# A change to a kernel

A Trainium2 kernel in raw Bass. Each change is traced through the code before it is run; then its result is given, and at the end why.

## The inputs

From the reference program:

~~~python
D_MODEL = 1024
BATCH = 1
SEQ = 1024
DEPTH = 2
DEC_BATCH = 1
DEC_SEQ = 64
PAST_LEN = 256
CHUNK = 64
N_MIXERS = 2
N_LRU_LAYERS = (DEPTH + 1) // 2
N_RWKV_LAYERS = DEPTH // 2
LRU_WIDTH = D_MODEL
LRU_BLOCKS = 8
LRU_BLOCK_DIM = LRU_WIDTH // LRU_BLOCKS
LRU_CONV = 4
LRU_C = 8.0
RWKV_HEAD = 64
RWKV_HEADS = D_MODEL // RWKV_HEAD
DECAY_LORA = 64
AAA_LORA = 64
GATE_LORA = 128
D_FF = 3 * D_MODEL
FFN_CONV = 3
RMS_EPS = 1e-6
GN_EPS = 64e-5
kernel_name = 'hybrid_rglru_rwkv7_convffn_stream_step'
~~~

The reference program's inputs, by name, type and shape:

~~~text
x_prompt: float32 [1, 1024, 1024]
x_sample: float32 [1, 64, 1024]
state_lru_conv: float32 [1, 1, 3, 1024]
state_lru_h: float32 [1, 1, 1024]
state_rwkv_shift: float32 [1, 1, 1024]
state_rwkv_wkv: float32 [1, 1, 16, 64, 64]
state_ffn_conv: float32 [2, 1, 2, 6144]
norm_mix: float32 [2, 1024]
norm_ffn: float32 [2, 1024]
norm_final: float32 [1024]
lru_w_x: float32 [1, 1024, 1024]
lru_b_x: float32 [1, 1024]
lru_w_y: float32 [1, 1024, 1024]
lru_b_y: float32 [1, 1024]
lru_conv_w: float32 [1, 4, 1024]
lru_conv_b: float32 [1, 1024]
lru_ga_w: float32 [1, 8, 128, 128]
lru_ga_b: float32 [1, 8, 128]
lru_gx_w: float32 [1, 8, 128, 128]
lru_gx_b: float32 [1, 8, 128]
lru_lambda: float32 [1, 1024]
lru_w_out: float32 [1, 1024, 1024]
lru_b_out: float32 [1, 1024]
rw_mu: float32 [1, 6, 1024]
rw_w_r: float32 [1, 1024, 1024]
rw_w_k: float32 [1, 1024, 1024]
rw_w_v: float32 [1, 1024, 1024]
rw_w_o: float32 [1, 1024, 1024]
rw_w0: float32 [1, 1024]
rw_w1: float32 [1, 1024, 64]
rw_w2: float32 [1, 64, 1024]
rw_a0: float32 [1, 1024]
rw_a1: float32 [1, 1024, 64]
rw_a2: float32 [1, 64, 1024]
rw_g1: float32 [1, 1024, 128]
rw_g2: float32 [1, 128, 1024]
rw_k_k: float32 [1, 1024]
rw_k_a: float32 [1, 1024]
rw_r_k: float32 [1, 16, 64]
rw_ln_w: float32 [1, 1024]
rw_ln_b: float32 [1, 1024]
ffn_w_up: float32 [2, 1024, 6144]
ffn_conv_w: float32 [2, 3, 6144]
ffn_conv_b: float32 [2, 6144]
ffn_w_down: float32 [2, 3072, 1024]
~~~

## The kernel

This version passes the check below. Parts that the changes do not touch are left out, as marked.

~~~python
from contextlib import ExitStack
import numpy as np
import concourse.bass as bass
from concourse import mybir
ALU = mybir.AluOpType
ACT = mybir.ActivationFunctionType
F32 = mybir.dt.float32
F32R = mybir.dt.float32r
P = 128
D = 1024
KT = D // P
SEQ, DEC = 1024, 64
# ... lines 13 to 20 left out
CHUNK = 64
NCH = (SEQ + DEC) // CHUNK
PACK = NCH * CHUNK
SUMW = PACK // 4
HEADS = 2
# ... lines 26 to 28 left out
BATCHES = [(0, 6), (6, 12), (12, 17)]
NB = len(BATCHES)
JOBS = KT * NB
BW = 6 * CHUNK
# ... lines 33 to 48 left out
C_ONES, C_BD, C_MG = 0, 128, 256
C_LV = 384
# ... lines 51 to 58 left out
    def at(self, name, n):
        unit = 16 if name.startswith("dma_") else 1
        n += name in PRIMED
        assert n > 0, name
        per = self.per.get(name, 0) if self.turn is not None else 0
        return self.sems[name], self.turn * (unit * per) + unit * n if per else unit * n
    def next(self, name, k=1):
        self.n[name] = self.n.get(name, 0) + k
        return self.at(name, self.n[name])
    def own(self):
        return self.at(self.latest, self.n[self.latest])
    def made(self, name, n=None):
        self.n[name] = self.n.get(name, 0) + 1 if n is None else n
        self.latest = name
        return self.sems[name], 16 if name.startswith("dma_") else 1
# ... lines 74 to 93 left out
M_PROJ = M_N2 + 1
M_OUT = M_PROJ + 2 + 6 * KT
# ... lines 96 to 99 left out
def lows(name, rows):
    both = (rows - ALONE) // 2
    return both + ALONE if name == "h_lo1" else both
# ... lines 103 to 111 left out
def build(nc, io):
    ctx = ExitStack()
    with ctx:
        base = -(-nc.sbuf_base // 64) * 64
        def at(name, shape, offset, dt=F32):
            return nc.alloc_sbuf_tensor_at(name, [P] + shape, dt, offset=base + offset)
# ... lines 118 to 138 left out
        CO = at("CO", [C_LV], o); o += C_LV * 4
# ... lines 140 to 149 left out
        assert o + base <= nc.sbuf_usable_end, (o + base, nc.sbuf_usable_end)
        o = h_at
        AR = at("AR", [NCH, 2, CHUNK], o); o += NCH * 512
        G = at("G", [NCH, HEADS, 3 * CHUNK], o); o += NCH * 1536
        MT = at("MT", [NCH, CHUNK], o); o += PACK * 4
        UV = at("UV", [NCH, HEADS, CHUNK], o); o += NCH * 512
        RA = at("RA", [NCH, 2, CHUNK], o); o += NCH * 512
        W = at("W", [6, CHUNK], o); o += BW * 4
        RT = at("RT", [6, CHUNK], o); o += BW * 4
        PT = at("PT", [6, CHUNK], o); o += BW * 4
        M = at("M", [6, CHUNK], o); o += BW * 4
        B = at("B", [6, CHUNK], o); o += BW * 4
        NN = at("NN", [2, 6, CHUNK], o); o += 2 * BW * 4
        NI = at("NI", [6, CHUNK], o); o += BW * 4
        assert o <= p_at
# ... lines 165 to 170 left out
        assert o <= t_at
# ... lines 172 to 178 left out
        X2 = at("X2", [PACK], o); o += PACK * 4
        X3 = at("X3", [PACK], o); o += PACK * 4
        assert o <= w_at
# ... lines 182 to 185 left out
        SCAN = at("SCAN", [BW], o); o += BW * 4
# ... lines 187 to 190 left out
        assert o <= c_at, (o, c_at)
        PS = ctx.enter_context(nc.psum_tensor("PS", [P, 8, 512], F32))
        ACC = [PS[:, 0:3, 0:CW], PS[:, 3:6, 0:CW]]
        PAIR = PS[:, 3:5, :].rearrange("p b c -> p (b c)")
        def sum_parts(m):
            spare = 3 * (m % 2) + 2
            return [(PS[:, spare, CW:CW + COLS - 1024], 1024, COLS), (PS[:, 6, :], 0, 512), (PS[:, 7, :], 512, 1024)]
        names = """raw_in dma_w0 dma_w1 dma_vec dma_const dma_x0 dma_x1 dma_x2 dma_x3 dma_x4 dma_x5 dma_x6 dma_x7 dma_gw0 dma_gw1 dma_fp0 dma_fp1 dma_fs0 dma_fs1
            dma_spill0 dma_spill1 dma_spill2 dma_lr0 dma_lr1 dma_lr2 dma_lr3 dma_lr4 dma_in0 dma_in1 dma_in2 dma_pq0 dma_pq1 dma_pq2 dma_pair dma_sin dma_const2 dma_state
            dma_m0 dma_m1 dma_m2 dma_load0 dma_load1 dma_load2 dma_load3
            dma_y0 dma_y1 dma_st
            w_hi w_lo acc_ready taken0 taken1 pads vprep absv hist kept tap conv gelu squared primed summed normed root_ln rstd y_dve
            h_full h_hi h_lo h_lo1 h_used mixhalf hf p_full p_hi p_lo tan root post
            lora lora_hi lora_lo lr_sig mu_w sh_hi sh_lo mu_part m_clear
            k_kk k_sq s_kk k_max k_ln k_rn k_scan k_ones k_ez2 k_ez1 k_arr k_ar k_ka k_k2 k_prep k_kn k_bk1 k_b k_bk k_bkh k_eye k_n1 k_ra0
            s_bon k_bonus k_tv k_vt k_g k_gm k_tb k_bkt k_l0 k_nm k_nti k_nsq k_bx k_lm k_bm k_mb k_mc k_mtc k_om
            k_ra k_rae k_w k_we k_sae k_rp k_rt k_pp k_q k_ch k_s k_y k_ys
            s_mean k_cent k_csq s_var k_gln k_grs k_pn k_pt k_padd k_out""".split()
        sems = {n: ctx.enter_context(nc.semaphore(n)) for n in names}
        def vec(name, k):
            c = VAT[name] + k
            return V[:, c:c + 1]
        ONES, MG = CO[:, 0:P], CO[:, C_MG:C_MG + P]
        HALF = [slice(0, CHUNK), slice(CHUNK, P)]
# ... lines 215 to 244 left out
        def _(sp):
# ... lines 246 to 257 left out
            sp.dma_start(CO[:, :], io["consts"][:, 0:C_LV]).then_inc(*t.made("dma_const"))
# ... lines 259 to 313 left out
            for name in ("h_lo", "h_lo1"):
                sp.wait_ge(*t.at(name, lows(name, 6 * KT)))
            sp.wait_ge(*t.at("dma_spill0", 6))
            for b in range(NB):
                for tile, j in ((KK, 4), (LW, 0), (AA, 1), (RR, 3)):
                    load(b, 0, tile, j, f"dma_in{b}")
            sp.wait_ge(*t.at("acc_ready", M_OUT - 1))
# ... lines 321 to 327 left out
            sp.wait_ge(*t.at("acc_ready", M_OUT))
            weight(W_OUT)
            weight(W_OUT + 1)
            for b, count in enumerate(SPILLS):
                sp.wait_ge(*t.at(f"dma_spill{b}", count))
            def result(k):
# ... lines 334 to 339 stand in the diff
                    sp.wait_ge(*t.at("k_g", 8 * (job + 2)))
                    sp.wait_ge(*t.at("k_bonus", job + 2))
                    for tile, j in ((LW, 0), (KK, 4), (AA, 1), (RR, 3), (VV, 5)):
                        load(b, f, tile, j, f"dma_in{b}")
                if 0 <= job < JOBS:
                    f, b = divmod(job, NB)
# ... lines 346 to 348 left out
                    if b == NB - 1:
                        sp.dma_start(SIN[:, :], io["wkv"][f]).then_inc(*t.made("dma_sin"))
                if job == JOBS - 1:
                    sp.wait_ge(*t.at("m_clear", 1))
                    for b in range(NB):
                        sp.wait_ge(*t.at(f"dma_m{b}", KT - 1))
                    for k in range(4):
                        result(k)
# ... lines 357 to 362 stand in the diff
                        sp.wait_ge(*t.next("k_s", NCH))
                        for q in range(2):
                            dst = io["wkv_out"][q][f]
                            sp.dma_start(dst, SE[q][:, :]).then_inc(*t.made("dma_state"))
            for job in range(-1, JOBS - 2):
# ... lines 368 to 379 stand in the diff
            ffn(1, W_FFN2, KT + 2 * FT)
            for cols in (WIDE, LAST):
                for k in range(KT):
                    sp.wait_ge(*t.next("y_dve"))
# ... lines 384 to 388 left out
        def _(act):
# ... lines 390 to 394 left out
            def w_hi(n, ready):
# ... lines 396 to 400 left out
                run(WH[n % 2][:, :, :], RAW[n % 2][:, :, :], ACT.Copy, "w_hi")
# ... lines 402 to 405 left out
            def norm(m, source, n=None, weights=None):
# ... lines 407 to 415 left out
                run(DV[:, 13, 0:1], CO[:, 0:1], ACT.Ln, "primed")
# ... lines 417 to 422 left out
            def scaled_hi(k, name):
                run(HH[:, k, :], X[:, k, :], ACT.Copy, "h_hi", scale=vec(name, k))
            def inverse_root(m, out):
# ... lines 426 to 430 left out
                run(out[:, 0:1024], PS[:, 6:8, :].rearrange("p b c -> p (b c)"), ACT.Ln, "root_ln", bias=RMS_EPS, scale=1.0 / D, own=False)
                run(out, out, ACT.Exp, "rstd", scale=-0.5)
            def h_hi(k, source="h_full", row=None):
                if source:
                    act.wait_ge(*t.next(source))
                run(HH[:, k, :], T[:, 4 + k % 4 if row is None else row, 0:COLS], ACT.Copy, "h_hi")
# ... lines 437 to 441 left out
            def p_hi(slot, src):
                act.wait_ge(*t.next("p_full"))
                run(PH[:, slot, :], src, ACT.Copy, "p_hi")
# ... lines 445 to 467 left out
            for k in range(KT):
                if k == 3:
                    evacuate(m, row3(T[:, 0, PAD:ROW]), ACT.Copy)
# ... lines 471 to 475 left out
            run(DV[:, 13, 0:1], CO[:, 0:1], ACT.Ln, "primed")
            evacuate(m + 1, row3(LS[0]), ACT.Copy)
# ... lines 478 to 561 left out
            assert (m, n) == (M_N2, W_PROJ)
            plus = added(m - KT)
            def added_and_shift(k):
                if k in (1, 3):
                    act.wait_ge(*t.next("mu_w"))
                    run(TR[:, 6 + k // 2, 0:D], T[:, k // 2, 0:D], ACT.Copy, "sh_hi")
# ... lines 568 to 572 left out
            def mix_half():
                nonlocal halves
                if halves < len(MIXES) * KT:
                    j, k = MIXES[halves // KT], halves % KT
                    name = "h_lo1" if k % 2 else "h_lo"
                    before = lows(name, 3 * KT + halves - k)
# ... lines 579 to 581 left out
                    elif k == 0:
                        for name in ("h_lo", "h_lo1"):
                            act.wait_ge(*t.at(name, lows(name, 3 * KT + halves)))
                    elif k >= 6:
                        act.wait_ge(*t.at(name, before + 1))
                    run(T[:, mix_row(halves), 0:COLS], HF[:, k, PAD:ROW], ACT.Copy, "mixhalf", scale=DV[:, j, k:k + 1])
                    halves += 1
            def mix_hi(m, k):
                nonlocal mixed
                if k < KT - 1:
                    act.wait_ge(*t.next("h_used"))
# ... lines 593 to 598 left out
            for k in range(KT):
                act.wait_ge(*t.at("hf", 2 * k + 3))
                run(HS[:, k, :], HF[:, k, PAD - 2:ROW], ACT.Copy, "h_hi")
# ... lines 602 to 608 left out
            half_acc = lambda h: ACC[m % 2][HALF[h]]
            run(row3(lora)[HALF[0]], half_acc(0), ACT.Tanh, "lora")
            run(row3(lora)[HALF[1]], half_acc(1), ACT.Copy, f"taken{m % 2}", n=m // 2 + 1)
            mix_hi(m + 1, KT - 1)
            evacuate(m + 1, row3(lora_g), ACT.Sigmoid)
            run(TR[:, 0, 0:COLS], lora, ACT.Copy, "lora_hi")
            w_hi(n + 1, m + 2)
            for name in ("h_lo", "h_lo1"):
                act.wait_ge(*t.at(name, lows(name, 3 * KT) + 3))
            run(TR[:, 2, 0:COLS], lora_g, ACT.Copy, "lora_hi")
            m, n = m + 2, n + 2
            spills = 2
            def spill(m, j, f, func, bias=0.0):
                nonlocal spills
                b = spills % 3
                row = SR[:, 0:COLS] if b == 2 else HF[:, 4, 0:COLS] if spills > 26 and b == 0 else T[:, 6 + b, 0:COLS]
                if spills >= 5:
                    act.wait_ge(*t.at(f"dma_spill{b}", (spills - 2) // 3))
                evacuate(m, row3(row), func, bias=bias)
                if t.latest:
                    act.wait_ge(*t.own())
                act.dma_start(scr[j, f], row).then_inc(*t.made(f"dma_spill{b}"))
                t.latest = f"taken{m % 2}"
                spills += 1
            spill(m, 3, 0, ACT.Copy)
# ... lines 634 to 656 left out
            for f in range(KT):
                spill(m, 2, f, ACT.Copy)
# ... lines 659 to 661 left out
            w_hi(n, m)
            n += 1
            for j in range(3, 6):
                for f in range(j == 3, KT):
# ... lines 666 to 677 stand in the diff
                    m += 1
# ... lines 679 to 685 stand in the diff
                    act.wait_ge(*t.next(f"dma_load{k % 4}", 2))
                    h_hi(k, None)
            def interval(job):
                has_s, has_l, has_n = 0 <= job < JOBS, 0 <= job + 1 < JOBS, job >= 1
                has_p, has_k = 0 <= job + 2 < JOBS, job + 3 < JOBS
                a, z = BATCHES[job % NB]
                la, lz = BATCHES[(job + 1) % NB]
                pb = (job + 2) % NB
                pa, pz = BATCHES[pb]
                lo, hi = pa * CHUNK, pz * CHUNK
                kf, kb = divmod(job + 3, NB)
                klo, khi = BATCHES[kb][0] * CHUNK, BATCHES[kb][1] * CHUNK
                pf, nf = (job + 2) // NB, (job - 1) // NB
                na, nz = BATCHES[(job - 1) % NB]
                q1 = Q1[:, na * CHUNK:nz * CHUNK]
                q, inv = job + 2, job + 1
                def bank(n, chunks_, half=slice(0, P)):
                    return PS[half, n, 0:chunks_ * CHUNK].rearrange("p (n c) -> p n c", c=CHUNK)
                def pair(n, s, half=slice(0, P)):
                    return PAIR[half, 0:n * P].rearrange("p (n s c) -> p n s c", s=2, c=CHUNK)[:, :, s, :]
                def turned(k):
                    if has_l:
                        act.wait_ge(*t.at("k_mb", MB_ALL * inv + (4 * k if k < LEVELS - 1 else MB_ALL)))
                        run(MT[:, la:lz, :], bank(5, lz - la), ACT.Copy, "k_mtc", own=False)
                def scaled_key():
                    if has_k and job > -3:
                        act.wait_ge(*t.next(f"dma_in{kb}", 10 if kb == NB - 1 else 5))
                        run(X1[:, klo:khi], KK[:, klo:khi], ACT.Copy, "k_kk", scale=PP[:, kf, 0:1], own=False)
                def key_square():
                    if has_k and job > -3:
                        act.wait_ge(*t.at("k_kk", job + 4))
                        run(X2[:, klo:khi], X1[:, klo:khi], ACT.Square, "k_sq", own=False)
                def turned_removal():
                    if has_l:
                        act.wait_ge(*t.at("k_nm", inv + 1))
                        run(RA[:, la:lz, 0, :], pair(lz - la, 1), ACT.Copy, "k_ra0", own=False)
                def spread_out():
                    if has_l:
                        act.wait_ge(*t.next("k_ra", 2))
                        run(RA[:, la:lz, 1, :], bank(7, lz - la), ACT.Copy, "k_rae", own=False)
                def norm_ln():
                    if has_k:
                        act.wait_ge(*t.next("k_max"))
                        run(X2[:, klo:khi], X2[:, klo:khi], ACT.Ln, "k_ln", scale=float(2 ** LNS), own=False)
                def norm_exp():
# ... lines 731 to 736 stand in the diff
                        for h in range(HEADS):
                            run(UV[HALF[h], a:z, h, :], pair(z - a, 1, HALF[h]), ACT.Copy, "k_sae", own=False)
                def solved_keys():
                    if has_s:
                        act.wait_ge(*t.at("k_w", 2 * job + 2))
                        run(W[:, 0:z - a, :], pair(z - a, 0), ACT.Copy, "k_we", own=False)
                def decay_in():
                    if has_p:
                        act.wait_ge(*t.next("k_scan"))
                        run(Z2[:, pa:pz, 1:], chunks(Z1[:, lo:hi]), ACT.Exp, "k_ez2", scale=-DECAY, own=False)
                def growth():
                    if has_p:
                        act.wait_ge(*t.at("k_ez2", job + 3))
                        run(Z1[:, lo:hi], Z1[:, lo:hi], ACT.Exp, "k_ez1", scale=DECAY, own=False)
                def key_factor():
                    if has_p:
                        run(X3[:, lo:hi], AA[:, lo:hi], ACT.Identity, "k_ka", scale=PP[:, pf, 1:2], bias=PP[:, pf, 3:4], own=False)
# ... lines 754 to 756 left out
                        run(q1, flat(Y)[:, na * CHUNK:nz * CHUNK], ACT.Square, "k_csq", own=False)
                def affine():
                    if has_n:
                        y = flat(Y)[:, na * CHUNK:nz * CHUNK]
# ... lines 761 to 766 stand in the diff
                            run(UV[HALF[1 - h], pa:pz, h, :], bank(3, pz - pa, HALF[1 - h]), ACT.Copy, "k_vt", own=False)
                def group_ln():
                    if has_n:
                        act.wait_ge(*t.next("s_var", 2))
                        run(q1, PS[:, 2, 0:(nz - na) * CHUNK], ACT.Ln, "k_gln", scale=1.0 / CHUNK, bias=GN_EPS, own=False)
# ... lines 772 to 775 left out
                def keys():
                    if has_p:
                        act.wait_ge(*t.next("k_tb", 2))
                        run(G[:, pa:pz, :, 2 * CHUNK:].rearrange("p n h c -> p h n c"),
                            PS[:, 3:5, 0:(pz - pa) * CHUNK].rearrange("p h (n c) -> p h n c", c=CHUNK), ACT.Copy, "k_bkt", own=False)
                def outputs_y():
                    if has_s:
# ... lines 783 to 785 left out
                        run(Y[:, a:z, :], bank(1, z - a), ACT.Copy, "k_ys", own=False)
# ... lines 787 to 789 left out
                if job == JOBS:
                    w_hi(W_OUT, M_OUT)
                centred_square()
                if job == JOBS:
# ... lines 794 to 805 left out
                if job == JOBS:
# ... lines 807 to 810 left out
                if job == JOBS:
# ... lines 812 to 817 left out
            for job in range(-3, JOBS + 1):
                interval(job)
            rows_in(4, 5)
            act.wait_ge(*t.at("k_out", JOBS))
            act.wait_ge(*t.at("dma_state", 2 * KT))
            w_hi(W_OUT + 1, M_OUT)
            rows_in(6, 7)
            m, n = M_OUT + KT, W_OUT + 2
            ready = added(m - KT)
            for k in range(KT):
# ... lines 828 to 832 left out
                if k == KT - 2:
                    for r in range(KT - 1):
                        act.wait_ge(*t.next("h_used"))
# ... lines 836 to 838 left out
            assert (m, n) == (M_N4, N_TILES)
# ... lines 840 to 851 left out
            run(DV[:, 13, 0:1], CO[:, 0:1], ACT.Ln, "primed")
# ... lines 853 to 856 left out
            final_root(PS[:, 6:8, 0:CW], row2(T[:, 2, WIDE]))
            for k in range(4, KT):
                final_square(m + k, k, LAST, sums)
            run(DV[:, 13, 0:1], CO[:, 0:1], ACT.Ln, "primed")
            final_root(PS[:, 0, 0:CW], T[:, 2, LAST])
        @block.gpsimd
        def _(pool):
# ... lines 864 to 916 left out
            assert n == W_PROJ
# ... lines 918 to 948 left out
            assert n == W_OUT
# ... lines 950 to 953 left out
            def interval(job):
                has_l, has_p, has_n = 0 <= job + 1 < JOBS, 0 <= job + 2 < JOBS, job >= 1
                la, lz = BATCHES[(job + 1) % NB]
                pa, pz = BATCHES[(job + 2) % NB]
                lo, hi = pa * CHUNK, pz * CHUNK
                na, nz = BATCHES[(job - 1) % NB]
                nlo, nhi = na * CHUNK, nz * CHUNK
                def near_left():
                    if has_p:
# ... lines 963 to 967 left out
                        for h in range(HEADS):
                            tt(NN[HALF[1 - h], 1, 0:n, :], G[HALF[h], pa:pz, h, 0:CHUNK],
                               LV[HALF[h], 1, :].unsqueeze(1).to_broadcast([CHUNK, n, CHUNK]), ALU.mult, "k_n1")
                def unit_plus():
                    if has_p:
                        n = pz - pa
                        pool.wait_ge(*t.at("k_n1", 2 * job + 6))
                        if has_l:
                            pool.wait_ge(*t.at("k_mb", MB_ALL * (job + 1) + 4))
                        tt(NI[:, 0:n, :], NN[:, 1, 0:n, :], IST[:, :].unsqueeze(1).to_broadcast([P, n, CHUNK]),
                           ALU.add, "k_nti", own=False)
                def receptance():
                    if has_p:
                        pool.wait_ge(*t.next("k_ez2"))
                        tt(AR[:, pa:pz, 1, :], chunks(RR[:, lo:hi]), Z2[:, pa:pz, 1:], ALU.mult, "k_arr", own=False)
                def unit_key():
                    if has_p:
                        pool.wait_ge(*t.next("k_rn"))
                        tt(X1[:, lo:hi], X1[:, lo:hi], X2[:, lo:hi], ALU.mult, "k_kn", own=False)
                def taken_key():
                    if has_p:
                        pool.wait_ge(*t.at("k_kn", job + 3))
                        tt(X2[:, lo:hi], X1[:, lo:hi], AA[:, lo:hi], ALU.mult, "k_b", own=False)
                def grown_taken():
                    if has_p:
                        pool.wait_ge(*t.at("k_ez1", job + 3))
                        pool.wait_ge(*t.at("k_b", job + 3))
                        tt(BK[HALF[0], pa:pz, 0, :], chunks(X2[HALF[0], lo:hi]), chunks(Z1[HALF[0], lo:hi]), ALU.mult, "k_bk", own=False)
                def grown_key():
                    if has_p:
                        pool.wait_ge(*t.at("k_ez1", job + 3))
                        pool.wait_ge(*t.next("k_k2"))
                        tt(BK[:, pa:pz, 1, :], chunks(KK[:, lo:hi]), chunks(Z1[:, lo:hi]), ALU.mult, "k_bk1", own=False)
# ... lines 1001 to 1008 left out
                def gated():
                    if has_n:
                        b = (job - 1) % NB
                        pool.wait_ge(*t.next(f"dma_pq{b}", 2 if b == NB - 1 else 1))
# ... lines 1013 to 1019 left out
                if job == JOBS:
                    pool.wait_ge(*t.at("k_pp", JOBS))
# ... lines 1022 to 1027 left out
            for job in range(-3, JOBS + 1):
# ... lines 1029 to 1034 left out
        def _(pe):
            t = Tally(pe, sems)
            def split_product(m, blocks, last=None):
# ... lines 1038 to 1040 left out
                for i, (wh, wl, xh, xl, before, after) in enumerate(blocks):
                    if before:
                        before()
                    for q, (a, b) in enumerate(((wh, xh), (wh, xl), (wl, xh))):
                        for j in range(CH):
                            mm = pe.matmul(acc[:, j, :], a, b[:, j * CW:(j + 1) * CW],
                                           start=(i == 0 and q == 0), stop=(i == len(blocks) - 1 and q == 2))
# ... lines 1048 to 1059 stand in the diff
                for d in range(KT):
                    if d % 4 == 0:
                        pe.wait_ge(*t.next("w_lo"))
                    w = (n + d // 4) % 2
                    split_product(m + d, [(WH[w][:, 2 * (d % 4) + k, :], WL[w][:, 2 * (d % 4) + k, :],
# ... lines 1065 to 1077 left out
            def sums_of_squares(m, spare_next):
                pe.wait_ge(*t.next("summed", KT - 1))
                t.n["squared"] += KT
                for i, (out, a, z) in enumerate(sum_parts(m)):
                    mm = pe.matmul(out, ONES, T[:, 3, a:z], start=True, stop=True, skip_group_check=True)
# ... lines 1083 to 1101 left out
            up(m, n, fresh=True, alone=True)
            up(m + 1, n + 1)
            pe.wait_ge(*t.at("dma_const", 1))
            pe.wait_ge(*t.at("taken0", 1))
            t.n["squared"] = t.n["root_ln"] = 0
            sums_of_squares(m + 2, True)
            up(m + 2, n + 2)
            gates(m + 3, 0)
            up(m + 5, n + 3)
            gates(m + 6, 1)
            m, n = m + 8, n + 4
            for g in range(1, LRU_GROUPS):
                up(m, n)
                up(m + 1, n + 1)
                gates(m + 2, 2 * g)
                up(m + 4, n + 2)
                gates(m + 5, 2 * g + 1)
                up(m + 7, n + 3)
                m, n = down(m + 8, n + 4, g - 1)
            m, n = down(m, n, LRU_GROUPS - 1)
            def final_down(m, n):
                pe.wait_ge(*t.next("p_lo", 2))
                for a, z in ((0, 2), (2, 3)):
                    for d in range(KT):
# ... lines 1126 to 1137 left out
                        if a and d == 3:
                            pe.wait_ge(*t.next("summed", KT - 1))
                            for j in range(2):
                                mm = pe.matmul(PS[:, 6 + j, 0:CW], ONES, T[:, 3, j * CW:(j + 1) * CW], start=True, stop=True)
                            mm.then_inc(*t.made("normed"))
                pe.wait_ge(*t.next("summed", KT - 2))
                pe.matmul(PS[:, 0, 0:CW], ONES, T[:, 3, LAST], start=True, stop=False)
                pe.wait_ge(*t.next("squared", 2 * KT))
                pe.matmul(PS[:, 0, 0:CW], ONES, T[:, 5, LAST], start=False, stop=True).then_inc(*t.made("normed"))
            def ffn(m, n, final=False):
                def step(m, n, fresh=False):
                    for q in range(4):
                        up(m + q, n + q, fresh=fresh and q == 0, alone=True,
                           between=(lambda: sums_of_squares(m, False)) if fresh and q == 1 else None)
                    return m + 4, n + 4
                m, n = step(m, n, fresh=True)
# ... lines 1154 to 1168 left out
            for k, q in [(k, q) for k in range(KT - 2) for q in range(2)] + [(k, q) for q in range(2) for k in (KT - 2, KT - 1)]:
# ... lines 1170 to 1172 left out
                    for i, (w, x, c) in enumerate(((WH[s][:, k, :], HS, 2), (WL[s][:, k, :], HS, 2), (sh, HS, 1), (sl, HS, 1),
                                                   (WH[s][:, k, :], HSL, 2), (sh, HSL, 1))):
                        if q == 0 and i == 4:
                            pe.wait_ge(*t.next("h_lo1"))
# ... lines 1177 to 1181 left out
                    if q == 1 and k < KT - 1:
                        mm.then_inc(*t.made("h_used"))
            m, n = m + 2, n + 2
            up(m, n, fresh=True)
# ... lines 1186 to 1189 left out
            for f in range(KT):
                for q in range(2):
                    pe.wait_ge(*t.at(f"taken{(m + q) % 2}", (m + q) // 2))
                for i, (w, r) in enumerate(((WH[s], 0), (WH[s], 1), (WL[s], 0))):
                    for j in range(CH):
                        for q in range(2):
                            mm = pe.matmul(ACC[(m + q) % 2][:, j, :], w[HALF[q], f, :], TR[HALF[q], r, j * CW:(j + 1) * CW],
# ... lines 1197 to 1201 left out
            s = n % 2
            pe.wait_ge(*t.next("w_lo"))
            pe.wait_ge(*t.next("lora_lo"))
            for f in range(KT):
# ... lines 1206 to 1220 stand in the diff
                f, b = divmod(job, NB)
                a, z = BATCHES[b]
                la, lz = BATCHES[(job + 1) % NB]
                pb = (job + 2) % NB
                pa, pz = BATCHES[pb]
                ka, kz = BATCHES[(job + 3) % NB]
                na, nz = BATCHES[(job - 1) % NB]
# ... lines 1228 to 1234 left out
                def mul(out, lhsT, rhs, event=None, first=True):
                    mm = pe.matmul(out, lhsT, rhs, start=first, stop=True, skip_group_check=True)
                    if event:
                        mm.then_inc(*t.made(event))
                def tile(bank, h, i, w=CHUNK):
                    return PS[HALF[h], bank, i * w:(i + 1) * w]
                def sums(src, event, reader, count):
                    nonlocal bank2
                    if bank2:
                        pe.wait_ge(*t.at(*bank2))
                    bank2 = (reader, count)
                    for h in range(HEADS):
# ... lines 1247 to 1253 stand in the diff
                    if has_n:
                        held(("k_ys", job))
                        sums(flat(Y)[:, na * CHUNK:nz * CHUNK], "s_mean", "k_cent", job)
                def variances():
# ... lines 1258 to 1260 left out
                def bonus_sums():
                    if has_p:
                        held(("k_prep", q + 1))
                        sums(X3[:, pa * CHUNK:pz * CHUNK], "s_bon", "k_bonus", q + 1)
                def solved():
                    if not has_s:
                        return
                    held(("k_mtc", (LEVELS - 1) * (job + 1)), ("k_rae", job + 1), *([("k_ra0", inv + 1)] if has_l else []))
                    for i in range(a, z):
                        for h in range(HEADS):
                            mul(PAIR[HALF[h], (i - a) * P:(i - a + 1) * P], MT[HALF[1 - h], i, :],
                                RA[HALF[1 - h], i, :, :].rearrange("p s c -> p (s c)"), "k_w" if i == z - 1 else None)
                def moves_and_left(k):
# ... lines 1274 to 1277 left out
                    for i in range(6):
                        if has_s and a + i < z:
                            for h in range(HEADS):
                                mul(PAIR[HALF[h], i * P:(i + 1) * P], W[HALF[h], i, :], G[HALF[h], a + i, h, CHUNK:],
                                    "k_rp" if a + i == z - 1 else None)
                        if has_l and la + i < lz:
                            for h in range(HEADS):
                                mul(tile(6, 1 - h, i), G[HALF[h], la + i, h, 0:CHUNK], M[HALF[h], i, :],
                                    "k_lm" if la + i == lz - 1 else None)
                def fresh_state():
# ... lines 1288 to 1290 left out
                    for i in range(a, z):
                        for h in range(HEADS):
                            mul(tile(0, h, i - a), G[:, i, h, 2 * CHUNK:], UV[:, i, h, :], "k_q" if i == z - 1 else None, i == a)
                def fresh_out():
# ... lines 1295 to 1297 left out
                    for i in range(a, z):
                        for h in range(HEADS):
                            mul(tile(1, h, i - a), UV[:, i, h, :], G[:, i, h, CHUNK:2 * CHUNK], None, i == a)
                def link(i):
# ... lines 1302 to 1307 left out
                    for h in range(HEADS):
                        mul(tile(0, h, i), PT[HALF[h], i, :], S[HALF[h], :], "k_ch", False)
                    if i == 0:
                        held(("k_rt", job + 1))
                    for h in range(HEADS):
                        mul(tile(1, h, i), S[HALF[h], :], RT[HALF[h], i, :], "k_y" if c == z - 1 else None, False)
                def powers():
                    if not has_l:
                        return
                    held(("k_nm", inv + 1), ("k_n1", 2 * inv + 2), ("k_bm", lm * inv))
                    for i in range(la, lz):
                        for h in range(HEADS):
                            p = HALF[1 - h]
                            mul(tile(6, 1 - h, i - la), NN[p, 1, i - la, :], NN[p, 0, i - la, :], "k_nsq" if i == lz - 1 else None)
                def seed():
# ... lines 1323 to 1325 left out
                    for i in range(la, lz):
                        end = "k_mb" if i == lz - 1 else None
                        for h in range(HEADS):
                            p = HALF[1 - h]
                            mul(tile(7, h, i - la), NI[p, i - la, :], B[p, i - la, :], end, i == la)
                        for h in range(HEADS):
                            p = HALF[1 - h]
                            mul(tile(5, 1 - h, i - la), B[p, i - la, :], NI[p, i - la, :], end, i == la)
                def left_times(k):
# ... lines 1335 to 1337 left out
                    for i in range(la, lz):
                        for h in range(HEADS):
                            mul(tile(6, 1 - h, i - la), G[HALF[h], i, h, 0:CHUNK], M[HALF[h], i - la, :],
                                "k_lm" if i == lz - 1 else None)
                def grow(k):
# ... lines 1343 to 1345 left out
                    for i in range(la, lz):
                        end = "k_mb" if i == lz - 1 else None
                        if k < LEVELS - 1:
                            for h in range(HEADS):
                                mul(tile(7, h, i - la), MT[HALF[1 - h], i, :], B[HALF[1 - h], i - la, :], end, False)
                        for h in range(HEADS):
                            mul(tile(5, 1 - h, i - la), B[HALF[1 - h], i - la, :], MT[HALF[1 - h], i, :], end, False)
# ... lines 1353 to 1435 left out
        def _(dve):
# ... lines 1437 to 1696 left out
            def rest_of(k):
                dve.wait_ge(*t.at("h_hi", 2 * KT + k + 1))
                tt(HSL[:, k, :], HF[:, k, PAD - 2:ROW], HS[:, k, :], ALU.subtract, "h_lo1")
# ... lines 1700 to 1733 left out
            fill(Z2[:, :, 0:1], 1.0, "k_ones")
            dve.wait_ge(*t.at("dma_const2", 3))
            copy(BK[:, :, SLOTS - 1, :], IST[:, :].unsqueeze(1).to_broadcast([P, NCH, CHUNK]), "k_eye")
            def interval(job):
                has_s, has_l, has_n = 0 <= job < JOBS, 0 <= job + 1 < JOBS, job >= 1
                has_p, has_k = 0 <= job + 2 < JOBS, job + 3 < JOBS
                f, b = divmod(job, NB)
                a, z = BATCHES[b]
                la, lz = BATCHES[(job + 1) % NB]
                pb = (job + 2) % NB
                pa, pz = BATCHES[pb]
                lo, hi = pa * CHUNK, pz * CHUNK
                kf, kb = divmod(job + 3, NB)
                klo, khi = BATCHES[kb][0] * CHUNK, BATCHES[kb][1] * CHUNK
                pf = (job + 2) // NB
                na, nz = BATCHES[(job - 1) % NB]
                ncols = slice(na * CHUNK, nz * CHUNK)
                q, inv = job + 2, job + 1
                def bank(n, count):
                    return PS[:, n, 0:count * CHUNK].rearrange("p (n c) -> p n c", c=CHUNK)
# ... lines 1754 to 1773 left out
                def floor():
                    if has_k:
                        dve.wait_ge(*t.next("s_kk", 2))
                        ts(X2[:, klo:khi], PS[:, 2, 0:khi - klo], 1e-24, None, ALU.max, ALU.bypass, "k_max", own=False)
                def scan():
                    if has_p:
                        dve.wait_ge(*t.next(f"dma_in{pb}", 10 if pb == NB - 1 else 5))
                        dve.tensor_tensor_scan(Z1[:, lo:hi], SCAN[:, 0:hi - lo], LW[:, lo:hi], 0.0,
                                               ALU.mult, ALU.add).then_inc(*t.made("k_scan"))
                def key():
                    if has_p:
                        dve.wait_ge(*t.next("k_ka"))
                        tt(KK[:, lo:hi], X3[:, lo:hi], KK[:, lo:hi], ALU.mult, "k_k2", own=False)
                def removal():
                    if has_p:
                        dve.wait_ge(*t.next("k_kn"))
                        dve.wait_ge(*t.next("k_ez2"))
                        stt(AR[:, pa:pz, 0, :], chunks(X1[:, lo:hi]), -1.0, Z2[:, pa:pz, 0:CHUNK], ALU.mult, ALU.mult, "k_ar", own=False)
                def grown_half():
                    if has_p:
                        dve.wait_ge(*t.next("k_b"))
                        dve.wait_ge(*t.at("k_ez1", job + 3))
                        tt(BK[HALF[1], pa:pz, 2, :], chunks(X2[HALF[1], lo:hi]), chunks(Z1[HALF[1], lo:hi]), ALU.mult, "k_bkh", own=False)
                def weighted():
                    if has_p:
                        dve.wait_ge(*t.at("k_k2", job + 3))
                        stt(X3[:, lo:hi], RR[:, lo:hi], PP[:, pf, 2:3], KK[:, lo:hi], ALU.mult, ALU.mult, "k_prep", own=False)
                def bonus():
                    if has_p:
# ... lines 1803 to 1807 left out
                        tt(BON[:, lo:hi], PS[:, 2, 0:hi - lo], VV[:, lo:hi], ALU.mult, "k_bonus", own=False)
                def masked(g):
                    if has_p:
# ... lines 1811 to 1813 left out
                        tt(G[:, ga:gz, :, 0:P].rearrange("p n h c -> p h n c"),
                           PS[:, 3:5, 0:n * P].rearrange("p h (n c) -> p h n c", c=P),
                           MG.unsqueeze(1).unsqueeze(1).to_broadcast([P, HEADS, n, P]), ALU.mult, "k_gm", own=False)
# ... lines 1817 to 1824 left out
                def state(i):
# ... lines 1826 to 1835 left out
                    ts(out[:, :], PS[:, 0, i * CHUNK:(i + 1) * CHUNK], Z2[:, c, CHUNK:CHUNK + 1], None, ALU.mult, ALU.bypass, "k_s", own=False)
                def centred():
                    if has_n:
                        dve.wait_ge(*t.next("s_mean", 2))
                        stt(flat(Y)[:, ncols], PS[:, 2, 0:(nz - na) * CHUNK], -1.0 / CHUNK, flat(Y)[:, ncols],
# ... lines 1841 to 1869 left out
            for job in range(-3, JOBS - 1):
                interval(job)
            dve.wait_ge(*t.at("k_bk1", JOBS))
            fill(T[:, 4:8, SEQ:SAMPLE], 0.0, "m_clear")
            interval(JOBS - 1)
            interval(JOBS)
# ... lines 1876 to 1878 left out
            for b in range(NB):
                dve.wait_ge(*t.at(f"dma_m{b}", KT))
            m = M_OUT
# ... lines 1882 to 1909 left out
    upto, before = s[:, None] <= s[None, :], s[:, None] < s[None, :]
# ... lines 1911 to 1922 left out
def layout(a):
    f = lambda name: np.asarray(a[name])
    up, dn = f("ffn_w_up"), f("ffn_w_down")
# ... lines 1926 to 1991 left out
~~~

## The check

Each version is built for the chip and then run in the instruction-level simulator with its race detector on. The run must end, and the outputs must be finite and agree with the reference within bounds. A version can fail by a data race, a semaphore race, a deadlock, NaN or inf, wrong values, a read of memory that it has not written, or a refusal by the build. The simulator fills memory that was never written with NaN and refuses most reads of bytes that still belong to an earlier tile.

## Change 1, to the kernel above

~~~diff
--- before.py
+++ after.py
@@ -334,6 +334,8 @@
                 b = k % 4
                 sp.dma_start(T[:, 4 + b, 0:SEQ], scrm[k][:, 0:SEQ]).then_inc(*t.made(f"dma_load{b}"))
                 sp.dma_start(T[:, 4 + b, SAMPLE:COLS], scrm[k][:, SEQ:PACK]).then_inc(*t.made(f"dma_load{b}"))
+            def row_free(k):
+                sp.wait_ge(*t.at("h_lo1", lows("h_lo1", 6 * KT) + k - 3))
             def interval(job):
                 if job + 4 < JOBS:
                     f, b = divmod(job + 4, NB)
@@ -357,6 +359,10 @@
                 if job >= 1:
                     f, b = divmod(job - 1, NB)
                     a, z = BATCHES[b][0] * CHUNK, BATCHES[b][1] * CHUNK
+                    if job == JOBS:
+                        for k in range(4, KT - 1):
+                            row_free(k)
+                            result(k)
                     sp.wait_ge(*t.next("k_out"))
                     sp.dma_start(scrm[f][:, a:z], GG[:, a:z]).then_inc(*t.made(f"dma_m{b}"))
                     if b == NB - 1:
@@ -368,12 +374,10 @@
                 interval(job)
             for job in range(JOBS - 2, JOBS + 1):
                 interval(job)
-            for k in range(4, KT):
-                sp.wait_ge(*t.at("h_lo1", lows("h_lo1", 6 * KT) + k - 3))
-                if k == KT - 1:
-                    for b in range(NB):
-                        sp.wait_ge(*t.at(f"dma_m{b}", KT))
-                result(k)
+            row_free(KT - 1)
+            for b in range(NB):
+                sp.wait_ge(*t.at(f"dma_m{b}", KT))
+            result(KT - 1)
             for q in range(W_OUT + 2, W_FFN2 + 2):
                 weight(q)
             sp.dma_start(io["small"], ST[:, :, :]).then_inc(*t.made("dma_st"))
@@ -666,12 +670,14 @@
                     if f == KT - 1 and j < 5:
                         for k in range(KT):
                             mix_hi(m, k)
-                    if f == KT - 1 and j == 5:
+                    if f == KT - 2 and j == 5:
                         act.wait_ge(*t.at("k_om", 1))
                         act.wait_ge(*t.at("dma_spill0", 8))
-                        act.wait_ge(*t.next("dma_in0", 5))
+                        act.wait_ge(*t.next("dma_in0", 4))
                         run(X1[:, 0:BW], KK[:, 0:BW], ACT.Copy, "k_kk", scale=PP[:, 0, 0:1])
                         run(X2[:, 0:BW], X1[:, 0:BW], ACT.Square, "k_sq")
+                        t.n["dma_in0"] += 1
+                        break
                     spill(m, j, f, ACT.Copy)
                     if j < 5 and f - (j == 3) < 6:
                         mix_half()
@@ -679,7 +685,7 @@
                     if j < 5 or f < KT - 2:
                         w_hi(n, m)
                         n += 1
-            assert m == M_OUT
+            assert m == M_OUT - 2
             act.wait_ge(*t.at("dma_spill1", SPILLS[1]))
             def rows_in(*rows):
                 for k in rows:
@@ -731,6 +737,8 @@
                     if has_k:
                         act.wait_ge(*t.at("k_ln", job + 4))
                         run(X2[:, klo:khi], X2[:, klo:khi], ACT.Exp, "k_rn", scale=-0.5, bias=0.5 * LNS * float(np.log(2.0)), own=False)
+                    if job == -3:
+                        spill(M_OUT - 2, 5, KT - 2, ACT.Copy)
                 def solved_values():
                     if has_s:
                         act.wait_ge(*t.at("k_w", 2 * job + 2))
@@ -761,6 +769,8 @@
                         act.wait_ge(*t.next("k_pn"))
                         run(y, y, ACT.Identity, "k_pt", scale=PQ[:, nf, 0:1], bias=PQ[:, nf, 1:2], own=False)
                 def values():
+                    if job == -2:
+                        spill(M_OUT - 1, 5, KT - 1, ACT.Copy)
                     if has_p:
                         act.wait_ge(*t.next("k_tv", 2))
                         for h in range(HEADS):
@@ -1048,12 +1058,12 @@
                     if after:
                         mm.then_inc(*t.made(after))
                 mm.then_inc(*t.made("acc_ready"))
-            def up(m, n, fresh=False, release=False, alone=False, between=None):
+            def up(m, n, fresh=False, release=False, alone=False, between=None, at=2):
                 s = n % 2
                 pe.wait_ge(*t.next("w_lo"))
                 split_product(m, [(WH[s][:, k, :], WL[s][:, k, :], HH[:, k, :], HL[:, k, :],
                                    (lambda k=k: pe.wait_ge(*t.next("h_lo1" if k % 2 or alone else "h_lo"))) if fresh else
-                                   between if k == 2 else None,
+                                   between if k == at else None,
                                    "h_used" if release and k < KT - 1 else None) for k in range(KT)])
             def down(m, n, s):
                 pe.wait_ge(*t.next("p_lo", 2))
@@ -1206,15 +1216,24 @@
                 split_product(m, [(WH[s][:, f, :], WL[s][:, f, :], TR[:, 2, 0:COLS], TR[:, 3, 0:COLS], None, None)])
                 m += 1
             n += 1
+            def first_key_squares():
+                pe.wait_ge(*t.at("taken0", M_OUT // 2))
+                pe.wait_ge(*t.at("k_sq", 1))
+                for h in range(HEADS):
+                    pe.matmul(PS[HALF[h], 2, 0:BW], CO[HALF[h], C_BD + h * CHUNK:C_BD + (h + 1) * CHUNK], X2[HALF[h], 0:BW],
+                              start=True, stop=True, skip_group_check=True).then_inc(*t.made("s_kk"))
             for j in range(3):
                 for f in range(j == 0, KT):
-                    up(m, n, fresh=(f == 0), release=(j < 2 and f == KT - 1))
+                    if j == 2 and f == KT - 1:
+                        pe.wait_ge(*t.at("k_max", 1))
+                    up(m, n, fresh=(f == 0), release=(j < 2 and f == KT - 1),
+                       between=first_key_squares if j == 2 and f == KT - 2 else None)
                     m, n = m + 1, n + 1
             assert (m, n) == (M_OUT, W_OUT)
             pe.wait_ge(*t.at("dma_const2", 3))
             pe.wait_ge(*t.at("taken0", (M_OUT + 1) // 2))
             pe.wait_ge(*t.at("taken1", M_OUT // 2))
-            bank2 = None
+            bank2 = ("k_max", 1)
             def interval(job):
                 has_s, has_l, has_n = 0 <= job < JOBS, 0 <= job + 1 < JOBS, job >= 1
                 has_p, has_k = 0 <= job + 2 < JOBS, job + 3 < JOBS
@@ -1247,7 +1266,7 @@
                         mul(PS[HALF[h], 2, 0:src.shape[-1]], CO[HALF[h], C_BD + h * CHUNK:C_BD + (h + 1) * CHUNK],
                             src[HALF[h]], event)
                 def key_squares():
-                    if has_k:
+                    if has_k and job > -3:
                         held(("k_sq", job + 4))
                         sums(X2[:, ka * CHUNK:kz * CHUNK], "s_kk", "k_max", job + 4)
                 def means():
~~~

### Trace

1. The hunks in order.
- SP `result` area: adds `row_free(k)`, a wait on `h_lo1`.
- SP `interval`, `job == JOBS`: `row_free(k); result(k)` for k = 4..6 now come before the last `k_out` wait.
- SP tail: only k = 7 is left, after `dma_m{b}` reaches KT.
- ACT value projection (j = 5): the first key square moves from f = 7 to f = 6. Its `dma_in0` wait is 4 plus a hand increment, and `break` skips the spills of m = M_OUT-2 and M_OUT-1.
- ACT assert: M_OUT-2. The line `act.wait_ge(*t.at("dma_spill1", SPILLS[1]))` stays.
- ACT `norm_exp`, job -3: spills M_OUT-2.
- ACT `values`, job -2: spills M_OUT-1.
- PE `up`: new argument `at=2`.
- PE `first_key_squares`: bank 2, waits on `taken0` and `k_sq`, makes `s_kk`. It sits inside `up(M_OUT-2)`, and `up(M_OUT-1)` waits for `k_max` 1. `bank2` starts as `("k_max", 1)`.
- PE `key_squares`: skipped at job -3.

2. SP results. For k = 4, 5, 6 the `T` row is 4 + k % 4 = 4, 5, 6, first used by k = 0, 1, 2. `row_free` asks `h_lo1` for base + 1, 2, 3, the same counts as before. Does `scrm[4..6]` hold data by then? At job == JOBS-1 the queue has waited for `dma_m{b}` at KT-1 = 7, so f = 0..6 are stored. k = 7 still waits for KT. Whether DVE makes the three `h_lo1` increments without needing the last `k_out` store lies in omitted lines. The printed lines show no cycle there.

3. `dma_in0` count. SP loads KK, LW, AA and RR under `dma_in0`, four DMAs, and then waits `acc_ready` M_OUT-1. Could a fifth load's early engine increments fill the wait for 64? The Trainium skill, in DMA: Bandwidth & Descriptors, warns that two DMAs in flight on one semaphore can do that. `acc_ready` M_OUT-1 is the completion of product index M_OUT-2. Inside that product `first_key_squares` waits for `k_sq` 1, which ACT makes only after its `dma_in0` 4 wait. A fifth load placed after SP's wait is therefore ordered behind ACT's wait. The VV load itself is in an omitted line. `t.n["dma_in0"] += 1` brings the tally back to 5.

4. PSUM of the first key square. ACC[0] is banks 0-2 and ACC[1] is banks 3-5. At j = 2, f = 6 on PE, m = M_OUT-2. If M_OUT is odd, that product is in ACC[1], while bank 2 was last used by M_OUT-3, whose evacuation makes `taken0` (M_OUT-3)//2 + 1 = M_OUT//2, exactly the count waited for. If M_OUT were even, the wait would name the product that is still open. The base `M_N2` is not printed; the printed LRU groups and FFN steps advance in even numbers and M_PROJ adds 1, which suggests odd. Width BW = 384 fits a 512-column bank. `s_kk` is made twice, matching DVE's `next("s_kk", 2)`. `up(M_OUT-1)` writes banks 0-2 only after `k_max` 1, so DVE's read of bank 2 is finished. The CO and X2 operands start on the same partitions for each half, and both are SBUF fp32.

5. Delayed evacuations on PE's side. PE enters its intervals only after `taken0` (M_OUT+1)//2 and `taken1` M_OUT//2, so both delayed spills must be reached without PE interval work. At job -3, ACT has `has_s`, `has_l` and `has_p` false. It waits for `k_max` 1 (fed by step 4), runs Ln and Exp, then spills. At job -2 the second spill stands before `k_tv`. Whether `values` is called before `norm_ln`, which needs `k_max` 2 from a PE that is still held, is decided in omitted call lists. This stays an open point.

6. ACT between the `break` and interval(-3). The surviving line is `act.wait_ge(*t.at("dma_spill1", SPILLS[1]))`. Which spills increment `dma_spill1`? `spills` starts at 2 and `b = spills % 3`. The first call, (3, 0), is index 2 (b = 2). If j = 0 and j = 1 spill eight rows each, they take 3..18, and j = 2 takes 19..26. The test `spills > 26 and b == 0` fits that boundary. Then j = 3, f = 1..7 takes 27..33, j = 4 takes 34..41 and j = 5 takes 42..49.

7. Cross-check of the numbering. b = 0 indices are 3, 6, ..., 24, ..., so the eighth is 24, the last that uses `T[:, 6]`. This is the one named by `t.at("dma_spill0", 8)` before X1 and X2 are written. If all of them go through `spill`, M_OUT = M_PROJ + 2 + 48 also gives 48 spilled products, indices 2..49. Then index 48 (f = 6) has b = 0 and index 49 (f = 7) has b = 1, in `T[:, 7]`.

8. Count for b = 1 on that assumption: indices 4, 7, ..., 49, sixteen DMAs. The wait inside `spill` agrees: at 49 it asks for (49-2)//3 = 15 earlier ones. Then, after the `break`, only indices up to 47 have been issued, so `dma_spill1` can reach 15 * 16 = 240 and no more.

9. What is `SPILLS[1]`? Its definition is left out. SP uses the tuple as `for b, count in enumerate(SPILLS): sp.wait_ge(*t.at(f"dma_spill{b}", count))`, before its interval loads of later rows of scratch, including the value rows f = 7, and no other printed wait covers those stores. So it reads as the full total, 16 each, a threshold of 256. The old code placed ACT's wait after all spills, where the total could be met.

10. Following that threshold. ACT stands at `dma_spill1` >= 256 before `for job in range(-3, JOBS + 1)`. The sixteenth increment comes from `spill(M_OUT - 1, 5, KT - 1, ACT.Copy)` inside `values()` at job -2, on the same ACT stream after that wait. No other engine issues it: `act.dma_start(scr[j, f], row)` is the only printed producer. ACT waits on its own later instruction. PE finishes `up(M_OUT-1)`, since DVE's `k_max` 1 needs nothing from ACT's intervals, and then holds at `taken1`/`taken0`. SP holds at its `SPILLS` loop and DVE at its first wait for `k_kn`. All stop.

11. Remaining places. The late writes of the delayed spills beside interval buffers, and AR written while PE still reads HH, depend on omitted layouts. Both come after the blocked ACT wait, except DVE and Pool work that does not need ACT.

12. Weighing. The stop in step 10 is met on every schedule, provided `SPILLS[1]` is the total, which its SP use and the index count both support. The call-order question of step 5 would be another hang. A layout race is possible but unproven from the printed lines. The forecast is that the run stops with ACT waiting for a spill that it has moved behind the wait.

Verdict before the run: it deadlocks (chance of passing: 13 in 100).

### Result

The version failed with a data race.

~~~text
RaceCondition: Single-core race (core 0)
WRITE(AR_79) without proper synchronization with prior op READ(HH_50) which is PE instruction #9141, but this WRITE is only synchronized with PE instructions through #9134.
Prior Instruction I-14738 :  PE Matmult out=[dt.float32@PS_set:[[4096, 128], [1, 364]]] in=[dt.float32r@HH_50_set:[[8736, 128], [1, 364]], dt.float32r@WL1_64_set:[[1024, 128], [1, 128]]] start_tensor_calc=False stop_tensor_calc=False tile_size=(128, 128) tile_position=(0, 0) 
Current Instruction I-30819 : DVE TensorScalarPtr wait:S[k_ez2]>=1 out=[dt.float32@AR_79_set:[[2176, 128], [128, 6], [1, 64]]] in=[dt.float32@X1_101_set:[[1088, 128], [1, 384]], -1, dt.float32@Z2_95_set:[[1105, 128], [65, 6], [1, 64]]] op0=AluOpType.mult reverse0=False op1=AluOpType.mult reverse1=False apply_transpose=False is_tensor_scalar_addr=False is_scalar_tensor_tensor=True is_tensor_tensor_scan=False negate_second_output=False  update:S[k_ar]++1
~~~

## Trying a fix

DVE's `removal` at job -2 writes `AR` while PE instruction #9141 reads `HH`; `AR` is placed at `h_at`, and the message shows the overlap. #9141 multiplies `WL1` with `HH` at k = 0, j = 0, the seventh matmul of a product. So #9134 is likely the last of product M_OUT-2, and #9141 belongs to M_OUT-1. Formerly both spills preceded ACT's intervals, so `k_ez2` followed both products. Now `spill(M_OUT - 1, ...)` stands in `values`, too late for `k_ez2`; `s_kk` is also earlier. Step 11 left this pair open; `k_ez2` >= 1 refutes step 10's stop. Having `k_ez2` follow product M_OUT-1 is one way to order the write. Spilling in `decay_in` covers both `removal` and Pool's `receptance`; a wait in `removal` alone would miss the latter.

~~~diff
--- before.py
+++ after.py
@@ -750,4 +750,6 @@
                         run(W[:, 0:z - a, :], pair(z - a, 0), ACT.Copy, "k_we", own=False)
                 def decay_in():
+                    if job == -2:
+                        spill(M_OUT - 1, 5, KT - 1, ACT.Copy)
                     if has_p:
                         act.wait_ge(*t.next("k_scan"))
@@ -770,6 +772,4 @@
                         run(y, y, ACT.Identity, "k_pt", scale=PQ[:, nf, 0:1], bias=PQ[:, nf, 1:2], own=False)
                 def values():
-                    if job == -2:
-                        spill(M_OUT - 1, 5, KT - 1, ACT.Copy)
                     if has_p:
                         act.wait_ge(*t.next("k_tv", 2))
~~~

The spill waits for product M_OUT-1 before ACT makes the first `k_ez2`, so both writers of `AR` follow PE's reads of `HH`. That product needs `k_max` 1, which comes from job -3, so the earlier wait closes no cycle there, and PE is released sooner. All spill counts stay. A hidden race remains possible: the early `s_kk` no longer orders DVE's `scan` behind the last product, and the moved result loads are untested. Chance of passing: 66 in 100.

The patched version passed the check.

The pass confirms that the earlier spill closes the reported race and brings no other fault in the check; the patched version was not run on a chip. It orders more than the reported race needs: the first decay `Exp`, which does not write `AR`, now follows the last product and its evacuation, so that overlap is given up. That the spill waits for the product rests on left-out lines of `evacuate`. The moved result loads passed with it, but their order rests partly on left-out lines.

## Why change 1 failed

The deciding rule is the Trainium skill's, in its architecture page: engines run in parallel and are ordered only by semaphores. Before the change `removal` was covered twice: by `k_ez2`, and by `k_kn`, whose chain began with an `s_kk` that PE made in `interval(-3)`, after every product. Moving both the spills and the first `s_kk` removed both covers. A chip could therefore overwrite operands still being read (not run).

The trace in hindsight. Step 11 named the pair, "AR written while PE still reads HH", and set it aside as coming "after the blocked ACT wait". Tracing `removal` back through `k_kn`, `k_rn`, `k_max` and `s_kk` to the moved matmuls would have shown that this chain does not cover `up(M_OUT-1)`. Its other wait, `k_ez2`, covers that product only if ACT calls `values` before `decay_in` at job -2. That order is in omitted lines, and the message shows that it gave no cover. The diff prints the move, and `o = h_at` suggests the overlap.

Steps 9 and 10 went wrong by giving `SPILLS[1]` the value 16, which came from the count of steps 6 to 8. The count of 16 `dma_spill1` DMAs rests on the stated assumption that j = 0 and j = 1 go through `spill`, which does not hold, and the threshold was unprinted. The run refutes the hang: the reported write waits for `k_ez2`, which ACT makes only after that wait, so the threshold was met before the second delayed spill. Step 12 rests its forecast on the same value and falls with it. The patched version leaves the wait alone and does not hang.

Step 5's open hang is gone from the patched version, where the second spill no longer depends on when `values` is called. Its pass therefore does not settle whether `values` came before `norm_ln` in the failing version.

To carry over. When a change makes a signal earlier or moves a wait later, list every access that was ordered through it, and the buffers that share its bytes. Check that some remaining wait still puts each access behind the earlier reads and writes of those bytes.
